# A change to a kernel

A Trainium2 kernel in Tile. Each change is traced through the code before it is run; then its result is given, and at the end why.

## The inputs

From the reference program:

~~~python
D_MODEL = 2048
BATCH = 1
SEQ = 256
DEPTH = 1
SSM_WIDTH = D_MODEL // 2
SSM_GROUP = 16
SSM_GROUPS = SSM_WIDTH // SSM_GROUP
SSM_STATE = 64
ATTN_WIDTH = D_MODEL - SSM_WIDTH
HEAD_DIM = 128
N_HEADS = ATTN_WIDTH // HEAD_DIM
DILATED_BRANCHES = ((128, 1), (512, 4), (2048, 16))
FFN_HIDDEN = ((8 * D_MODEL + 3 * 256 - 1) // (3 * 256)) * 256
IN_PROJ_WIDTH = SSM_WIDTH + 3 * ATTN_WIDTH
N_MOD = 6
DT_MIN = 1e-3
DT_MAX = 1e-1
NORM_EPS = 1e-6
MASK_VALUE = -1e30
GRID_W = 64
MEM_LEN = 256
EPS = 1e-6
NA_HEADS = 8
NA_HEAD_DIM = 128
NA_WIDTH = NA_HEADS * NA_HEAD_DIM
NA_ROWS_MAX = 8
NA_COLS = 16
MLA_HEADS = 8
MLA_Q_RANK = 512
MLA_KV_RANK = 256
MLA_NOPE_DIM = 128
MLA_ROPE_DIM = 64
MLA_V_DIM = 128
MLA_QK_DIM = MLA_NOPE_DIM + MLA_ROPE_DIM
MLA_WIDTH = MLA_HEADS * MLA_V_DIM
ROPE_THETA = 10000.0
Q_BLOCK = 128
D_MIX = NA_WIDTH + MLA_WIDTH
IN_WIDTH = 3 * NA_WIDTH + MLA_Q_RANK + MLA_KV_RANK + MLA_ROPE_DIM
X_HEADS = 4
X_HEAD_DIM = D_MODEL // X_HEADS
def setup_inputs(seed=0):
    out = dict(first_inputs(seed))
    for name, value in second_inputs(seed + 1).items():
        if name != "x":
            out[name + "_2"] = value
    return out
def setup_inputs(seed=0):
    import zlib
    import numpy as np
    out = dict(_drawn_inputs(seed))
    spreads = {}
    factors = {'norm1_w': 8.0,
     'ssm_a_re': 64.0,
     'ssm_a_im': 43.096,
     'ssm_log_dt': 60.272,
     'ssm_b_re': 60.352,
     'ssm_b_im': 64.0,
     'ssm_c_re': 60.232,
     'ssm_c_im': 64.0,
     'q_norm_w': 8.0,
     'k_norm_w': 8.0,
     'norm2_w': 7.186,
     'q_norm_2': 7.149,
     'kv_norm_2': 4.162,
     'na_out_norm_2': 5.143,
     'mla_out_norm_2': 5.336,
     'ln_mem_2': 8.0,
     'mem_norm_2': 8.0,
     'ln_ffn_2': 5.092,
     'final_norm_2': 8.068}
    for name, (base, spread) in spreads.items():
        noise = np.random.default_rng([zlib.crc32(name.encode()), seed]).standard_normal(out[name].shape)
        drawn = base * np.exp(spread * noise) if base else spread * noise
        out[name] = __import__('jax').numpy.asarray(drawn.astype(out[name].dtype))
    for name, factor in factors.items():
        out[name] = (out[name] * factor).astype(out[name].dtype)
    return out
~~~

## The kernel

This version passes the check below. Parts that the changes do not touch are left out, as marked.

~~~python
import math
from contextlib import ExitStack
import numpy as np
import concourse.bass as bass
import concourse.tile as tile
from concourse import mybir
from concourse.masks import make_identity
F32 = mybir.dt.float32
F32R = mybir.dt.float32r
AF = mybir.ActivationFunctionType
OP = mybir.AluOpType
AX = mybir.AxisListType
PSUM = bass.MemoryType.PSUM
DRAM = bass.MemoryType.DRAM
D = 2048
EPS = 1e-6
FG = 11
SECTIONS = ((0, 4), (4, 8), (8, 11))
NPAIR = 32
SP = 4
NSEC = NPAIR // SP
def _token_order():
    t = np.arange(256).reshape(2, 32, 4).transpose(0, 2, 1).reshape(256)
    return t
def _wtiles(w, cols=512):
    k, n = w.shape
    g = n // cols
    return np.ascontiguousarray(
        w.reshape(k // 512, 4, 128, g, cols).transpose(3, 0, 2, 1, 4))
def _pp(v):
    return np.ascontiguousarray(v.reshape(-1, 128).T)
def _vec_layout():
    names = (("c", 16), ("norm1_w", 16), ("norm2_w", 16), ("mem_norm_2", 16),
             ("ln_mix_2", 16), ("ln_mem_2", 16), ("ln_ffn_2", 16), ("q_norm_w", 1),
             ("k_norm_w", 1), ("q_norm_2", 4), ("kv_norm_2", 2), ("na_out_norm_2", 8),
             ("mla_out_norm_2", 8))
    out, o = {}, 0
    for n, k in names:
        out[n] = (o, k)
        o += k
    return out, o
VEC, NVEC = _vec_layout()
# ... lines 43 to 63 left out
def layout(inp):
# ... lines 65 to 77 left out
    a["w_out"] = _wtiles(g["w_out"][0])
# ... lines 79 to 102 left out
    def state(v):
        return v.reshape(32, 2, 64).transpose(1, 2, 0).reshape(128, 32)
    ldt = np.repeat(g["ssm_log_dt"][0].reshape(64, 1), 64, axis=1)
    dd = np.tile(g["ssm_d"][0].reshape(32, 32).T, (4, 1))
# ... lines 107 to 119 left out
def unlayout(o):
    t = o.reshape(4, 128, 2, 512).transpose(2, 1, 0, 3).reshape(256, 2048)
    out = np.empty((1, 256, 2048), t.dtype)
    out[0, _token_order()] = t
    return out
class Core:
    NU = 49
    NU2 = 11
    NR, NW = 4, 4
    def __init__(self, ctx, tc):
        self.tc, self.nc = tc, tc.nc
        nc = self.nc
        def pool(name, **k):
            return ctx.enter_context(tc.tile_pool(name=name, bufs=1, **k))
# ... lines 134 to 136 left out
        self.n = 0
        self.ident = self.const([128, 128], "ident")
        make_identity(nc, self.ident)
        self.ones = self.const([128, 128], "ones")
        nc.gpsimd.memset(self.ones, 1.0)
        self.mhalf = self.const([128, 8], "mhalf")
        nc.gpsimd.memset(self.mhalf, -0.5)
    def nm(self, p="t"):
        self.n += 1
        return f"{p}{self.n}"
    def const(self, shape, name):
        return self.cp.tile(list(shape), F32, name=name)
    def unit(self, shape=(128, 512), dtype=F32):
        return self.up.tile(list(shape), dtype, name=self.nm("u"), tag="u", bufs=self.NU)
    def small(self, n=8):
        m = 8 if n <= 8 else 32
        t = self.sp.tile([128, m], F32, name=self.nm("s"), tag=f"s{m}", bufs=24 if m == 8 else 12)
        return t[:, :n]
    def pg(self):
        return self.pp.tile([128, 2, 512], F32, name=self.nm("g"), tag="g", bufs=2)
    def pm(self, shape=(128, 512)):
        return self.pp.tile(list(shape), F32, name=self.nm("m"), tag="m", bufs=4)
    def raw(self, src):
        shape = list(src.shape)
        r = self.wp.tile(shape, F32, name=self.nm("r"), tag="r", bufs=self.NR)
        self.nc.sync.dma_start(r, src)
        return r
    def split_tile(self, r, shared):
        nc = self.nc
        cols = r.shape[-1]
        out = []
        for i in range(2):
            h = self.wp.tile([128, 2, cols], F32R, name=self.nm("h"), tag="h", bufs=self.NW)
            l = self.wp.tile([128, 2, cols], F32R, name=self.nm("l"), tag="l", bufs=self.NW)
            nc.scalar.activation(h, r[:, 2 * i:2 * i + 2], AF.Copy)
            e = nc.gpsimd if i < shared else nc.vector
            e.tensor_tensor(l, r[:, 2 * i:2 * i + 2], h.bitcast(F32), op=OP.subtract)
            out.append((h, l))
        return out
    def mm3(self, ps, acts, parts, first, last):
        nc = self.nc
        h, l = parts
        n = h.shape[-1]
        for k, (ah, al) in enumerate(acts):
            for t in range(2):
                s = slice(t * 128, (t + 1) * 128)
                nc.tensor.matmul(ps[:, t, :n], al[:, s], h[:, k], start=first and k == 0, stop=False)
                nc.tensor.matmul(ps[:, t, :n], ah[:, s], h[:, k], start=False, stop=False)
        for k, (ah, al) in enumerate(acts):
            for t in range(2):
                s = slice(t * 128, (t + 1) * 128)
                nc.tensor.matmul(ps[:, t, :n], ah[:, s], l[:, k], start=False,
                                 stop=last and k == len(acts) - 1)
    def tr4(self, src, k):
        ps = self.pm((128, 2, 256))
        for j in range(2):
            for t in range(2):
                self.nc.tensor.transpose(ps[:, j, t * 128:(t + 1) * 128],
                                         src[t][:, (k + j) * 128:(k + j + 1) * 128], self.ident)
        return ps
    def acts2(self):
        return self.unit((128, 2, 256), F32R), self.unit((128, 2, 256), F32R)
    def chunks(self, src, n=4, w=None, ab=None):
        nc = self.nc
        out = []
        for k in range(0, n, 2):
            ps = self.tr4(src, k)
            h, l = self.acts2()
            if w is None and ab is None:
                self.split(ps, h, l)
            for j in range(2):
                if w is not None:
                    self.split(ps[:, j], h[:, j], l[:, j], w(k + j))
                elif ab is not None:
                    a, b = ab(k + j)
                    f = self.up.tile([128, 256], F32, name=self.nm("f"), tag="f", bufs=3)
                    nc.scalar.activation(h[:, j], ps[:, j], AF.Identity, scale=a, bias=b)
                    nc.vector.tensor_scalar(f, ps[:, j], a, b, op0=OP.mult, op1=OP.add)
                    nc.vector.tensor_tensor(l[:, j], f, h[:, j].bitcast(F32), op=OP.subtract)
                out.append((h[:, j], l[:, j]))
        return out
    def split(self, ps, h, l, w=None):
        nc = self.nc
        if w is None:
            nc.scalar.activation(h, ps, AF.Copy)
            nc.vector.tensor_tensor(l, ps, h.bitcast(F32), op=OP.subtract)
        else:
            nc.scalar.activation(h, ps, AF.Copy, scale=w)
            nc.vector.scalar_tensor_tensor(l, ps, w, h.bitcast(F32), op0=OP.mult, op1=OP.subtract)
    def plain(self, src, w=1.0):
        out = []
        for k in (0, 2):
            ps = self.tr4(src, k)
            o = self.unit((128, 2, 256))
            self.nc.scalar.activation(o, ps, AF.Copy, scale=w)
            out.append(o)
        return out
    def sumsq(self, src, acc):
        n = src.shape[-1]
        j = self.up.tile([128, 512], mybir.dt.bfloat16, name=self.nm("j"), tag="junk", bufs=1)
        self.nc.scalar.activation(j[:, :n], src, AF.Square, accum_out=acc)
    def rstd(self, ss, n, width, out=None):
        nc = self.nc
        r = self.small(n) if out is None else out
        m = self.small(n)
        nc.vector.tensor_scalar(m, ss, 1.0 / width, EPS, op0=OP.mult, op1=OP.add)
        nc.gpsimd.tensor_tensor(r, m, self.mhalf[:, :n], op=OP.pow)
        return r
    def row_rstd(self, ss, out=None):
        t = self.small(2)
        self.nc.vector.tensor_reduce(t, ss, axis=AX.X, op=OP.add)
        return self.rstd(t, 2, float(D), out)
    def softmax(self, src, scale):
        nc = self.nc
        nm, sm, r = self.small(2), self.small(2), self.small(2)
        nc.vector.tensor_reduce(nm, src, axis=AX.X, op=OP.max, negate=True)
        if scale != 1.0:
            nc.vector.tensor_scalar(nm, nm, scale, None, op0=OP.mult)
        p = self.unit((128, 2, 256))
        for t in range(2):
            nc.scalar.activation(p[:, t], src[:, t], AF.Exp, bias=nm[:, t:t + 1], scale=scale,
                                 accum_out=sm[:, t:t + 1])
        nc.vector.reciprocal(r, sm)
        nc.gpsimd.tensor_tensor(p, p, r.unsqueeze(2).to_broadcast([128, 2, 256]), op=OP.mult)
        return p
    def flip(self, p):
        nc = self.nc
        ps = self.pm((128, 2, 256))
        for t in range(2):
            for s in range(2):
                nc.tensor.transpose(ps[:, s, t * 128:(t + 1) * 128], p[:, t, s * 128:(s + 1) * 128],
                                    self.ident)
        pt = self.unit((128, 2, 256))
        nc.scalar.activation(pt, ps, AF.Copy)
        return pt
    def values(self, ps, v, c, pt):
        for s in range(2):
            self.nc.tensor.matmul(ps, v[s][:, c * 128:(c + 1) * 128], pt[:, s], start=s == 0, stop=s == 1)
class Flow:
    def __init__(self, k):
        self.k = k
        self.order, self.fed, self.loaded = [], 0, []
        self.tasks = []
        self.ready = []
        self.main = None
        self.share, self.nth = (0,), 0
    def add(self, task, rate=1):
        self.tasks.append([task, rate, 0.0])
        return self.tasks[-1]
    def step(self):
        for e in list(self.tasks):
            e[2] += e[1]
            while e[2] >= 1:
                e[2] -= 1
                try:
                    next(e[0])
                except StopIteration:
                    self.tasks.remove(e)
                    break
    def until(self, cond):
        n = 0
        while not cond():
            self.step()
            n += 1
            assert n < 500, "nothing left that could bring it about"
    def feed(self, ahead):
        while self.fed < len(self.order) and len(self.loaded) < ahead:
            self.loaded.append(self.k.raw(self.order[self.fed][1]))
            self.fed += 1
    def run(self, main, other, tick):
        k = self.k
        next(main)
        for g in other.values():
            next(g)
        prev = None
        for kind, _ in self.order:
            self.feed(k.NR)
            r = self.loaded.pop(0)
            if kind != "w":
                other[kind].send(r)
                continue
            parts = k.split_tile(r, self.share[self.nth % len(self.share)])
            self.nth += 1
            if prev is not None:
                main.send(prev)
                self.step()
                tick()
            prev = parts
        try:
            main.send(prev)
        except StopIteration:
            pass
        self.until(lambda: not self.tasks)
def drain(s):
    for _ in s:
        pass
def pipeline(gens):
    live, gens = [], list(gens)
# ... lines 335 to 345 left out
class Ssm:
    def __init__(self, k, a, pool):
        self.k, self.a, self.pool = k, a, pool
        nc = k.nc
        self.p = pool.tile([128, 4, 32], F32, name="ssm_p")
        nc.sync.dma_start(self.p, a["ssm_p"])
        self.i32 = pool.tile([128, 32], F32, name="i32")
        nc.gpsimd.tensor_copy(self.i32, k.ident[:, 0:32])
        for q in range(1, 4):
            nc.gpsimd.tensor_tensor(self.i32, self.i32, k.ident[:, 32 * q:32 * q + 32], op=OP.add)
        self.sec = {}
        self.done = self.complete = -1
        self.late = None
    def params(self):
        k, nc = self.k, self.k.nc
        V = nc.vector
        NA = 7
        keep = lambda n: k.cp.tile([128, 32], F32, name=n)
        tmp = lambda: k.small(32)
        wide = lambda: k.up.tile([128, NA * 32], F32, name=k.nm("q"), tag="u", bufs=k.NU)
        def tt(a, b, op, out=None):
            o = (tmp if a.shape[-1] == 32 else wide)() if out is None else out
            V.tensor_tensor(o, a, b, op=op)
            return o
        def ts(a, s1, op0, s2=None, op1=None, out=None):
            o = (tmp if a.shape[-1] == 32 else wide)() if out is None else out
            if s2 is None:
                V.tensor_scalar(o, a, float(s1), None, op0=op0)
            else:
                V.tensor_scalar(o, a, float(s1), float(s2), op0=op0, op1=op1)
            return o
        def stt(a, s1, b, op0, op1):
            o = (tmp if a.shape[-1] == 32 else wide)()
            V.scalar_tensor_tensor(o, a, float(s1), b, op0=op0, op1=op1)
            return o
        are, aim, ldt = self.p[:, 0], self.p[:, 1], self.p[:, 2]
        base = k.cp.tile([128, 32], F32, name="base_e")
# ... lines 383 to 385 left out
        def exp(x):
            p = tmp()
            nc.gpsimd.tensor_tensor(p, base, x, op=OP.pow)
            c = ts(x, -100.0, OP.max, corr, OP.mult)
            c = tt(c, p, OP.mult)
            return tt(p, c, OP.add)
# ... lines 392 to 412 left out
        r2 = tt(r, r, OP.mult)
        yield
        def poly(cs):
            o = ts(r2, cs[0], OP.mult, cs[1], OP.add)
            for c in cs[2:]:
                o = tt(o, r2, OP.mult)
                o = ts(o, c, OP.add)
            return o
        f = math.factorial
        s = poly([1.0 / f(9), -1.0 / f(7), 1.0 / f(5), -1.0 / f(3)])
        s = tt(s, r2, OP.mult)
        s = tt(s, r, OP.mult)
        s = tt(s, r, OP.add)
        yield
        c = poly([-1.0 / f(10), 1.0 / f(8), -1.0 / f(6), 1.0 / f(4), -0.5])
        c = tt(c, r2, OP.mult)
        c = ts(c, 1.0, OP.add)
        yield
        ab = stt(kq, -1.0, kq, OP.mult, OP.max)
        ck = ts(ab, -1.0, OP.mult, 1.0, OP.add)
        sk = ts(ab, -1.0, OP.mult, 2.0, OP.add)
        sk = tt(sk, kq, OP.mult)
        sn = k.cp.tile([128, NA * 32], F32, name="sn")
        cs = k.cp.tile([128, NA * 32], F32, name="cs")
# ... lines 437 to 459 left out
    def prep(self, s):
        k, nc, pool = self.k, self.k.nc, self.pool
        G, A = nc.gpsimd, nc.scalar
# ... lines 463 to 465 left out
        def small():
            return pool.tile([128, 2, SP, 32], F32, name=k.nm("v"), tag="v32", bufs=3)
        def bb(x, n):
            return x[:, pr].unsqueeze(1).unsqueeze(3).to_broadcast([128, 2, SP, n])
        def cmul(o, a, b, n, conj=False):
            u, v = small()[:, :, :, :n], small()[:, :, :, :n]
            G.tensor_tensor(u, a, bb(b[0], n), op=OP.mult)
            G.tensor_tensor(v, a, bb(b[1], n), op=OP.mult)
            G.tensor_tensor(o[:, 0], u[:, 0], v[:, 1], op=OP.add if conj else OP.subtract)
            G.tensor_tensor(o[:, 1], u[:, 1], v[:, 0], op=OP.subtract if conj else OP.add)
        yield
        X = pool.tile([128, 2, SP, 4, 32], F32, name=k.nm("X"), tag="X", bufs=1)
        cmul(X[:, :, :, 3], bc[:, 0:2], self.z, 32)
        yield
        for j in (2, 1, 0):
            cmul(X[:, :, :, j], X[:, :, :, j + 1], self.abar, 32)
            if j == 2:
                self.finish()
            yield
        while self.done < s - 1:
            yield
        C = pool.tile([128, 2, SP, 5, 32], F32, name=k.nm("C"), tag="C", bufs=2)
        A.activation(C[:, 0, :, 0], bc[:, 2], AF.Copy)
        A.activation(C[:, 1, :, 0], bc[:, 3], AF.Copy, scale=-1.0)
        for j in range(4):
            cmul(C[:, :, :, j + 1], C[:, :, :, j], self.abar, 32, True)
            yield
        xt = [k.unit((128, SP, 128)) for _ in range(2)]
        for i in range(2):
            ps = k.pm((128, SP, 128))
            for j in range(SP):
                nc.tensor.transpose(ps[:, j], X[:, i, j].rearrange("p a b -> p (a b)"), k.ident)
            A.activation(xt[i], ps, AF.Copy)
        yield
        E = k.unit((128, 2, SP, 64))
# ... lines 501 to 514 left out
        T = k.unit((128, SP, 128))
# ... lines 516 to 520 left out
        self.late = (s, xt, C, T, E, m4, rep, dI)
    def finish(self):
        if self.late is None:
            return
        k, nc = self.k, self.k.nc
        s, xt, C, T, E, m4, rep, dI = self.late
        self.late = None
        ps = k.pm((128, SP, 4, 32))
        for j in range(SP):
            for i in range(2):
                nc.tensor.matmul(ps[:, j].rearrange("p a b -> p (a b)"),
                                 rep[i][:, j].rearrange("p a b -> p (a b)"),
                                 C[:, i, j, 0:4].rearrange("p a b -> p (a b)"), start=i == 0, stop=False)
            nc.tensor.matmul(ps[:, j, 0], k.ident, dI[:, j], start=False, stop=True)
        for q in range(4):
            r = slice(32 * q, 32 * q + 32)
            nc.scalar.activation(T[r, :, 32 * q:128].rearrange("p a (t c) -> p a t c", c=32),
                         ps[r, :, 0:4 - q], AF.Copy)
        self.sec[s] = (xt, C, T, E, m4)
    def run(self, s, u4, ytok):
        k, nc = self.k, self.k.nc
        V, G = nc.vector, nc.gpsimd
        xt, C, T, E, m4 = self.sec.pop(s)
        unit = lambda: k.unit((128, 2, SP, 64))
        S = k.pm((128, 2, SP, 64))
        for i in range(2):
            for q in range(SP):
                nc.tensor.matmul(S[:, i, q], xt[i][:, q], u4[:, q], start=True, stop=True)
        eb = [E[:, i].unsqueeze(1).to_broadcast([128, 2, SP, 64]) for i in range(2)]
        fl = lambda t: t.rearrange("p i a b -> p (i a b)")
        a, b, c = unit(), unit(), unit()
        V.tensor_tensor(a, S, eb[0], op=OP.mult)
        V.tensor_tensor(b, S, eb[1], op=OP.mult)
        V.tensor_tensor(a[:, 0], a[:, 0], b[:, 1], op=OP.add)
        V.tensor_tensor(a[:, 1], a[:, 1], b[:, 0], op=OP.subtract)
        V.tensor_tensor_scan(fl(b), fl(m4), fl(a), initial=0.0, op0=OP.mult, op1=OP.add)
        yield
        V.tensor_tensor(a, b, eb[0], op=OP.mult)
        V.tensor_tensor(c, b, eb[1], op=OP.mult)
        V.tensor_tensor(a[:, 0], a[:, 0], c[:, 1], op=OP.subtract)
        V.tensor_tensor(a[:, 1], a[:, 1], c[:, 0], op=OP.add)
        yield
        ps = k.pm((128, SP, 64))
        for q in range(SP):
            nc.tensor.matmul(ps[:, q], T[:, q], u4[:, q], start=True, stop=False)
            for i in range(2):
                nc.tensor.matmul(ps[:, q, 1:64], C[:, i, q, 1:5].rearrange("p a b -> p (a b)"),
                                 a[:, i, q, 0:63], start=False, stop=i == 1)
        self.done = s
        y4 = self.pool.tile([128, SP, 64], F32, name=k.nm("y"), tag="y4", bufs=2)
        nc.scalar.activation(y4, ps, AF.Gelu_apprx_tanh)
        yield
        for h in range(2):
            V.transpose(ytok[h].rearrange("p (a b) -> p a b", b=32), y4[:, :, 32 * h:32 * h + 32])
        self.complete = s
        yield
def build(ctx, tc, A, out):
    nc = tc.nc
    V, S, G, PE, SY = nc.vector, nc.scalar, nc.gpsimd, nc.tensor, nc.sync
    ctx.enter_context(tc.manual_schedule())
    k = Core(ctx, tc)
    fl = Flow(k)
    unit, keep = k.unit, lambda n, m=2: k.const([128, m], n)
    pool2 = []
    def unit2(shape=(128, 512)):
        return pool2[0].tile(list(shape), F32, name=k.nm("w"), tag="u2", bufs=k.NU2)
    vec = k.const([128, NVEC], "vec")
    S.dma_start(vec, A["vec"])
    mem = [[unit() for _ in range(2)] for _ in range(4)]
    def load_mem(gs):
        for g in gs:
            for t in range(2):
                SY.dma_start(mem[g][t], A["mem"][g][:, t])
    def v(n, i, m=1):
        return vec[:, VEC[n][0] + i:VEC[n][0] + i + m]
    W = fl.order
    def tiles(name, g, kbs):
        return [("w", A[name][g, kb]) for kb in kbs]
    def ada_tiles(*halves):
        return [("a", A["w_ada"][h, kb]) for h in halves for kb in range(8)]
    def mixed(ws, as_, lag=0):
        n, m = len(ws) - lag, len(as_)
        j = 0
        for i, w in enumerate(ws):
            W.append(w)
            while j < m and j * n < (i + 1) * m:
                W.append(as_[j])
                j += 1
        W.extend(as_[j:])
    R4 = range(4)
    mixed(sum([tiles("w_xk", g, R4) for g in R4] + [tiles("w_xv", g, R4) for g in R4], []),
          ada_tiles(2, 0, 3, 1), 3)
    PROJ = (("u", 0), ("q", 2), ("k", 4), ("v", 6), ("u", 1), ("q", 3), ("k", 5), ("v", 7))
    ADA = ada_tiles(4, 5, 8, 9, 6, 7)
    mixed(sum([tiles("w_in", g, R4) for _, g in PROJ], [])
          + sum([tiles("w_out", g, (2, 3)) for g in R4], [])
          + sum([tiles("w_glu", g, (0, 1)) for g in (0, 1)], [])
          + sum([tiles("w_out", g, (0, 1)) for g in R4], []), ADA, 3)
    def ffn_tiles(wg, wu, wd):
        ws = []
        for a, b in SECTIONS:
            for f in range(a, b):
                ws += tiles(wg, f, R4) + tiles(wu, f, R4)
            for g in R4:
                ws += tiles(wd, g, range(a, b))
        return ws
    f1 = ffn_tiles("wg1", "wu1", "wd1")
    mixed(f1[:32], ada_tiles(10, 11))
    W.extend(f1[32:])
    QKV = [(n, g) for g in (0, 1) for n in range(3)]
    for n, g in QKV[:3]:
        W.extend(tiles("w_qkv2", 2 * n + g, R4))
    W.extend(tiles("w_cq", 0, R4) + tiles("w_ckv", 0, R4))
    for n, g in QKV[3:]:
        W.extend(tiles("w_qkv2", 2 * n + g, R4))
    W.extend(tiles("w_ukv", 0, (0,)) + tiles("w_ukv", 1, (0,)))
    for g in (0, 2, 1):
        W.extend(tiles("w_uq", g, (0,)))
    for i in range(2):
        for g in R4:
            W.extend(tiles("w_out2", g, (2 * i, 2 * i + 1)))
    for g in R4:
        W.extend(tiles("w_xq", g, R4))
    XO = [(0, (0, 1, 2)), (1, (0, 1, 2)), (0, (3,)), (1, (3,)), (2, R4), (3, R4)]
    for g, kbs in XO:
        W.extend(tiles("w_xo", g, kbs))
    W.extend(ffn_tiles("wg2", "wu2", "wd2"))
    open_ps = {}
    def group(acts, done, kbs, key=None, first=True, last=True):
        ps = open_ps.pop(key) if not first else k.pg()
        for i, kb in enumerate(kbs):
            parts = yield
            fl.until(lambda: kb in acts)
            for j in range(2):
                k.mm3(ps, acts[kb][2 * j:2 * j + 2], parts[j], first and i == 0 and j == 0,
                      last and i == len(kbs) - 1 and j == 1)
        if last:
            fl.add(done(ps))
        else:
            open_ps[key] = ps
    def tok(ps, r=None, n=512):
        o = [unit() for _ in range(2)]
        for t in range(2):
            S.activation(o[t][:, :n], ps[:, t, :n], AF.Copy, scale=1.0 if r is None else r[:, t:t + 1])
        return o
    def row_stats(src, ss, g):
        for t in range(2):
            k.sumsq(src[t], ss[:, t, g:g + 1])
    new_ss = lambda name: k.const([128, 2, 4], name)
    x = [[None, None] for _ in R4]
    def load_x(g):
        for t in range(2):
            x[g][t] = unit()
            S.dma_start(x[g][t], A["x"][g][:, t])
    cond = k.const([128, 16], "cond")
    S.activation(cond, v("c", 0, 16), AF.Silu)
    cnt = k.const([128, 384], "cnt")
    rope = k.const([128, 2, 2, 32], "rope")
    wqk = k.const([128, 1], "wqk")
    V.tensor_tensor(wqk, v("q_norm_w", 0), v("k_norm_w", 0), op=OP.mult)
    V.tensor_scalar(wqk, wqk, 128.0 ** -0.5, None, op0=OP.mult)
    mk = [k.dp.tile([128, 4, 256], F32, name=f"mk{g}") for g in R4]
    mv = [k.dp.tile([128, 2, 512], F32, name=f"mv{g}") for g in R4]
    r_mem, r1 = keep("r_mem"), keep("r1")
    m_acts = {}
    ss_mem, ss1 = new_ss("ss_mem"), new_ss("ss1")
    def s_mem():
        for gs in ((0, 1), (2, 3)):
            load_mem(gs)
            for g in gs:
                m_acts[g] = k.chunks(mem[g], w=lambda j: v("mem_norm_2", 4 * g + j))
            fl.feed(1)
        yield
        for g in R4:
            row_stats(mem[g], ss_mem, g)
            if g % 2:
                yield
        mem.clear()
        k.row_rstd(ss_mem, r_mem)
    def keys(g):
        def done(ps):
            o = tok(ps, r_mem)
            yield
            kt = k.plain(o)
            yield
            for i in range(2):
                SY.dma_start(mk[g][:, 2 * i:2 * i + 2], kt[i])
        return done
    def vals(g):
        def done(ps):
            o = tok(ps, r_mem)
            yield
            for t in range(2):
                SY.dma_start(mv[g][:, t], o[t])
        return done
    md = {i: k.const([128, 16], f"mod{i}") for i in (0, 1, 3, 4)}
    gate = {2: [], 5: []}
    def s_ada():
        for h in (2, 0, 3, 1, 4, 5, 8, 9, 6, 7, 10, 11):
            acc = k.up.tile([128, 1024], F32, name=k.nm("acc"), tag="acc", bufs=2)
            G.memset(acc, 0.0)
            S.dma_start(acc[0:1], A["b_ada"][:, h * 1024:h * 1024 + 1024])
            for kb in range(8):
                r = yield
                for j in range(2):
                    V.scalar_tensor_tensor(acc, r[:, j], cond[:, 2 * kb + j:2 * kb + j + 1], acc,
                                           op0=OP.mult, op1=OP.add)
            fl.add(ada_end(h // 2, h % 2, acc))
        yield
    def ada_end(i, half, acc):
        if i in gate:
            yield
            for j in range(2):
                ps = k.pm()
                PE.matmul(ps, k.ones, acc[:, 512 * j:512 * j + 512], start=True, stop=True)
                row = (unit if i == 2 else unit2)()
                S.activation(row, ps, AF.Copy)
                gate[i].append(row)
            return
        yield
        ps = k.pm((128, 8))
        for j in range(8):
            PE.matmul(ps[:, j:j + 1], acc[:, j * 128:(j + 1) * 128], k.ones[:, 0:1], start=True, stop=True)
        o = md[i][:, 8 * half:8 * half + 8]
        if i in (1, 4):
            w = v("norm1_w" if i == 1 else "norm2_w", 8 * half, 8)
            V.scalar_tensor_tensor(o, ps, 1.0, w, op0=OP.add, op1=OP.mult)
        else:
            V.tensor_copy(o, ps)
        got.add((i, half))
        yield
    got = set()
    def scaled(g, r):
        xs = [unit() for _ in range(2)]
        for t in range(2):
            S.activation(xs[t], x[g][t], AF.Copy, scale=r[:, t:t + 1])
        return xs
    def modulate(xs, g, i):
        return k.chunks(xs, ab=lambda j: (md[i + 1][:, 4 * g + j:4 * g + j + 1],
                                          md[i][:, 4 * g + j:4 * g + j + 1]))
    acts1 = {}
    def s_norm1():
        for _ in range(8):
            yield
        for g in R4:
            load_x(g)
        S.dma_start(cnt, A["cnt1"])
        S.dma_start(rope, A["rope"].rearrange("p (a b c) -> p a b c", a=2, b=2))
        for _ in range(4):
            yield
        for g in R4:
            row_stats(x[g], ss1, g)
            yield
        k.row_rstd(ss1, r1)
        yield
        for g in R4:
            xs = scaled(g, r1)
            x[g] = [None, None]
            while (0, g // 2) not in got or (1, g // 2) not in got:
                yield
            acts1[g] = modulate(xs, g, 0)
            yield
    U4 = {}
    qT, kT, vt, rq = {}, {}, {}, {}
    def heads_rstd(o, out=None):
        ss = k.small(8)
        for t in range(2):
            for h in R4:
                k.sumsq(o[t][:, h * 128:(h + 1) * 128], ss[:, 4 * t + h:4 * t + h + 1])
        return k.rstd(ss, 8, 128.0, out)
    def done_u(g):
        def done(ps):
            o = tok(ps)
            for s in R4:
                u4 = unit((128, SP, 64))
                for t in range(2):
                    V.transpose(u4[:, :, 32 * t:32 * t + 32],
                                o[t][:, 128 * s:128 * s + 128].rearrange("p (a b) -> p a b", b=32))
                U4[4 * g + s] = u4
            yield
        return done
    def done_q(g):
        def done(ps):
            o = tok(ps)
            yield
            q = k.plain(o, wqk)
            rq[g] = heads_rstd(o, keep(f"rq{g}", 8))
            qT[2 * g], qT[2 * g + 1] = q
            yield
        return done
    def done_k(g):
        def done(ps):
            o = tok(ps)
            r = heads_rstd(o)
            yield
            for t in range(2):
                for h in R4:
                    ov = o[t][:, 128 * h:128 * h + 128]
                    S.activation(ov, ov, AF.Copy, scale=r[:, 4 * t + h:4 * t + h + 1])
            yield
            kT[2 * g], kT[2 * g + 1] = k.plain(o)
            yield
        return done
    def done_v(g):
        def done(ps):
            vt[g] = tok(ps)
            yield
        return done
    mix = {0: [], 1: [], 2: [], 3: []}
    mixed_acts = {}
    pair = {}
    def head1(h):
# ... lines 833 to 837 left out
        ps = k.pm((128, 384))
        PE.matmul(ps[:, 0:128], q[:, 0:128], kk[:, 0:128], start=True, stop=True)
        PE.matmul(ps[:, 128:384], q[:, 128:256], kk, start=True, stop=True)
        nm, sm, r = k.small(2), k.small(2), k.small(2)
        p = unit((128, 384))
        for t, c in enumerate(cols):
            V.scalar_tensor_tensor(p[:, c], ps[:, c], rq[h // 4][:, 4 * t + h % 4:4 * t + h % 4 + 1],
                                   b[:, c], op0=OP.mult, op1=OP.add)
            V.tensor_reduce(nm[:, t:t + 1], p[:, c], axis=AX.X, op=OP.max, negate=True)
            S.activation(p[:, c], p[:, c], AF.Exp, bias=nm[:, t:t + 1])
        yield
# ... lines 849 to 855 left out
        ps = k.pm((128, 384))
        for i in range(3):
            PE.transpose(ps[:, i * 128:(i + 1) * 128], p[:, i * 128:(i + 1) * 128], k.ident)
        pt = unit((128, 384))
        S.activation(pt, ps, AF.Copy)
        yield
        o = k.pm((128, 256))
        vv = [vt[h // 4][s][:, (h % 4) * 128:(h % 4 + 1) * 128] for s in range(2)]
        PE.matmul(o[:, 0:128], vv[0], pt[:, 0:128], start=True, stop=True)
        PE.matmul(o[:, 128:256], vv[0], pt[:, 128:256], start=True, stop=False)
        PE.matmul(o[:, 128:256], vv[1], pt[:, 256:384], start=False, stop=True)
        if h % 2 == 0:
            pair[0] = k.acts2()
        hh, ll = pair[0]
        k.split(o, hh[:, h % 2], ll[:, h % 2])
        mix[2 + h // 4].append((hh[:, h % 2], ll[:, h % 2]))
        if h % 4 == 3:
            mixed_acts[2 + h // 4] = mix[2 + h // 4]
        yield
    def s_heads1():
        for g in range(2):
            while g not in vt or 2 * g + 1 not in kT or 2 * g + 1 not in qT:
                yield
            yield from pipeline([head1(h) for h in range(4 * g, 4 * g + 4)])
    ssm_scope = ExitStack()
    ssm = Ssm(k, A, ssm_scope.enter_context(tc.tile_pool(name="ssm", bufs=1)))
    ytok = {}
    glu_acts = {}
    def s_prep():
        yield from ssm.params()
        for s in range(NSEC):
            yield from ssm.prep(s)
        for _ in range(3):
            yield
        ssm.finish()
    def s_run():
        for s in range(NSEC):
            while s not in U4 or s not in ssm.sec:
                yield
            if s % 4 == 0:
                ytok[s // 4] = [unit() for _ in range(2)]
            y = [ytok[s // 4][t][:, 128 * (s % 4):128 * (s % 4) + 128] for t in range(2)]
            yield from ssm.run(s, U4.pop(s), y)
            if s % 4 == 3:
                glu_acts[s // 4] = k.chunks(ytok[s // 4])
    def done_glu(g):
        def done(ps):
            m = [unit() for _ in range(2)]
            for t in range(2):
                S.activation(m[t], ps[:, t], AF.Sigmoid)
                V.tensor_tensor(m[t], m[t], ytok[g][t], op=OP.mult)
            yield
            mixed_acts[g] = k.chunks(m)
            if g == 1:
                ytok.clear()
            yield
        return done
    ss2, ss3 = new_ss("ss2"), new_ss("ss3")
    r2, r3 = keep("r2"), keep("r3")
    acts2, acts3 = {}, {}
    def add_gated(ps, g, i):
        for t in range(2):
            m = unit()
            V.tensor_tensor(m, ps[:, t], gate[i][g], op=OP.mult)
            V.tensor_tensor(x[g][t], x[g][t], m, op=OP.add)
    def out1(g, last):
        def done(ps):
            add_gated(ps, g, 2)
            if last:
                row_stats(x[g], ss2, g)
            yield
        return done
    def norm2():
        mixed_acts.clear()
        gate[2].clear()
        k.row_rstd(ss2, r2)
        for g in R4:
            acts2[g] = modulate(scaled(g, r2), g, 3)
            if g:
                yield
    def ffn(acts, rs, finish):
        for a, b in SECTIONS:
            hid = {}
            for f in range(a, b):
                sl = [unit2() for _ in range(2)]
                def done_g(ps, sl=sl):
                    for t in range(2):
                        S.activation(sl[t], ps[:, t], AF.Silu, scale=1.0 if rs is None else rs[:, t:t + 1])
                    yield
                def done_u(ps, sl=sl, f=f, hid=hid):
                    for t in range(2):
                        if rs is None:
                            V.tensor_tensor(sl[t], ps[:, t], sl[t], op=OP.mult)
                        else:
                            V.scalar_tensor_tensor(sl[t], ps[:, t], rs[:, t:t + 1], sl[t],
                                                   op0=OP.mult, op1=OP.mult)
                    yield
                    hid[f] = k.chunks(sl)
                    yield
                yield from group(acts, done_g, R4)
                yield from group(acts, done_u, R4)
            for g in R4:
                yield from group(hid, finish(g, b == FG), range(a, b))
            hid.clear()
    def fin1(g, last):
        def done(ps):
            add_gated(ps, g, 5)
            if last:
                row_stats(x[g], ss3, g)
                yield
                acts3[g] = k.chunks(x[g], w=lambda j: v("ln_mix_2", 4 * g + j))
                if g == 3:
                    k.row_rstd(ss3, r3)
                    gate[5].clear()
            yield
        return done
    q2T, k2T, v2 = {}, {}, {}
    def done_qkv(n, g):
        def done(ps):
            o = tok(ps, r3)
            yield
            if n == 2:
                v2[g] = o
            else:
                d = (q2T, k2T)[n]
                d[2 * g], d[2 * g + 1] = k.plain(o)
            yield
        return done
    def apply_rope(src, dst, nh, t):
        c = rope[:, 0, t].unsqueeze(1).to_broadcast([128, nh, 32])
        s = rope[:, 1, t].unsqueeze(1).to_broadcast([128, nh, 32])
        x1, x2 = src[:, :, 0:32], src[:, :, 32:64]
        a, b = unit2((128, nh, 32)), unit2((128, nh, 32))
        G.tensor_tensor(a, x1, c, op=OP.mult)
        G.tensor_tensor(b, x2, s, op=OP.mult)
        G.tensor_tensor(dst[:, :, 0:32], a, b, op=OP.subtract)
        a, b = unit2((128, nh, 32)), unit2((128, nh, 32))
        V.tensor_tensor(a, x1, s, op=OP.mult)
        V.tensor_tensor(b, x2, c, op=OP.mult)
        V.tensor_tensor(dst[:, :, 32:64], a, b, op=OP.add)
    lat = {}
    cq_acts = {}
    def done_cq(ps):
        o = tok(ps, r3)
        ss = k.small(2)
        for t in range(2):
            k.sumsq(o[t], ss[:, t:t + 1])
        lat["rq"] = k.rstd(ss, 2, 512.0, keep("r_cq"))
        yield
        cq_acts[0] = k.chunks(o, w=lambda j: v("q_norm_2", j))
        yield
# ... lines 1007 to 1019 left out
        ps = k.tr4([e.rearrange("p a b -> p (a b)") for e in kp], 0)
# ... lines 1021 to 1025 left out
        def done(ps):
            o = tok(ps, lat["rq"])
            if g == 2:
                d = [unit() for _ in range(2)]
                for t in range(2):
                    apply_rope(o[t].rearrange("p (a b) -> p a b", a=8),
                               d[t].rearrange("p (a b) -> p a b", a=8), 8, t)
                o = d
                yield
            yield
            a, b = k.plain(o)
            if g < 2:
                qnT[2 * g], qnT[2 * g + 1] = a, b
            else:
                qrT[0], qrT[1] = a, b
            yield
        return done
    def done_ukv(i, g):
        def done(ps):
            o = tok(ps, lat["rkv"])
            yield
            if i == 0:
                knT[2 * g], knT[2 * g + 1] = k.plain(o)
            else:
                v3[g] = o
            yield
        return done
# ... lines 1053 to 1055 left out
    def head_out(i, h, pt, vv, c, wname):
        ps = k.pm((128, 256))
# ... lines 1058 to 1068 left out
        else:
            s = k.up.tile([128, 256], F32, name=k.nm("f"), tag="f", bufs=3)
# ... lines 1071 to 1085 left out
        ps = k.pm((128, 2, 256))
# ... lines 1087 to 1097 left out
        ps = k.pm((128, 2, 256))
# ... lines 1099 to 1107 left out
    def s_heads2():
        for g in range(2):
            while g not in v2 or 2 * g + 1 not in k2T or 2 * g + 1 not in q2T:
                yield
            yield from pipeline([head_na(h) for h in range(4 * g, 4 * g + 4)])
        while 3 not in qnT or 1 not in qrT or 3 not in knT or 1 not in v3 or "kr" not in lat:
            yield
        yield from pipeline([head_mla(h) for h in range(8)])
# ... lines 1116 to 1119 left out
        def done(ps):
            while ("r", i) not in sq:
                yield
            for t in range(2):
                V.scalar_tensor_tensor(x[g][t], ps[:, t], sq["r", i][:, t:t + 1], x[g][t],
                                       op0=OP.mult, op1=OP.add)
            if i == 1:
                row_stats(x[g], ss4, g)
                yield
                acts4[g] = k.chunks(x[g], w=lambda j: v("ln_mem_2", 4 * g + j))
                if g == 3:
                    k.row_rstd(ss4, r4)
            yield
        return done
    def done_xq(h):
        def done(ps):
            kt = [unit((128, 2, 256)) for _ in range(2)]
            vv = [unit() for _ in range(2)]
            for i in range(2):
                S.dma_start(kt[i], mk[h][:, 2 * i:2 * i + 2])
                S.dma_start(vv[i], mv[h][:, i])
            o = tok(ps, r4)
            yield
            q = k.plain(o)
            yield
            ps = k.pm((128, 2, 256))
            for t in range(2):
                for c in R4:
                    PE.matmul(ps[:, t], q[c // 2][:, c % 2, t * 128:(t + 1) * 128], kt[c // 2][:, c % 2],
                              start=c == 0, stop=c == 3)
            p = k.softmax(ps, 512.0 ** -0.5)
            yield
            pt = k.flip(p)
            yield
            xa = []
            for n in range(2):
                o = k.pm((128, 2, 256))
                for c in range(2):
                    k.values(o[:, c], vv, 2 * n + c, pt)
                hh, ll = k.acts2()
                k.split(o, hh, ll)
                xa += [(hh[:, c], ll[:, c]) for c in range(2)]
            x_acts[h] = xa
            yield
        return done
    def out3(g):
        def done(ps):
            for t in range(2):
                V.tensor_tensor(x[g][t], ps[:, t], x[g][t], op=OP.add)
            row_stats(x[g], ss5, g)
            yield
            acts5[g] = k.chunks(x[g], w=lambda j: v("ln_ffn_2", 4 * g + j))
            if g == 3:
                k.row_rstd(ss5, r5)
            yield
        return done
    def fin2(g, last):
        def done(ps):
            for t in range(2):
                V.tensor_tensor(x[g][t], ps[:, t], x[g][t], op=OP.add)
            if last:
                row_stats(x[g], ss6, g)
            yield
        return done
    fn = []
    def main():
        prep = fl.add(s_prep(), 2)
        fl.add(s_norm1())
        yield from group(m_acts, keys(0), R4)
        fl.share = (1,)
        for g in (1, 2, 3):
            yield from group(m_acts, keys(g), R4)
        for g in R4:
            yield from group(m_acts, vals(g), R4)
        m_acts.clear()
        fl.share = (1, 0)
        prep[1] = 2.5
        fl.add(s_run())
        fl.add(s_heads1())
        done = {"u": done_u, "q": done_q, "k": done_k, "v": done_v}
        for n, g in PROJ:
            yield from group(acts1, done[n](g % 2), R4)
        acts1.clear()
        for g in R4:
            load_x(g)
        for g in R4:
            yield from group(mixed_acts, out1(g, False), (2, 3))
        fl.share = (1,)
        for g in range(2):
            yield from group(glu_acts, done_glu(g), (0, 1))
        glu_acts.clear()
        for g in R4:
            yield from group(mixed_acts, out1(g, True), (0, 1))
        fl.until(lambda: not fl.tasks)
        ssm_scope.close()
        pool2.append(ctx.enter_context(tc.tile_pool(name="pool2", bufs=1)))
        fl.share = (0,)
        fl.add(norm2())
        yield from ffn(acts2, None, fin1)
        acts2.clear()
        for n, g in QKV[:3]:
            yield from group(acts3, done_qkv(n, g), R4)
        fl.add(s_heads2())
        yield from group(acts3, done_cq, R4)
        yield from group(acts3, done_ckv, R4)
        for n, g in QKV[3:]:
            yield from group(acts3, done_qkv(n, g), R4)
        acts3.clear()
        for i in range(2):
            parts = yield
            fl.until(lambda: "ckv" in lat)
            for g in range(2):
                ps = k.pg()
                k.mm3(ps, lat["ckv"], parts[g], True, True)
                fl.add(done_ukv(i, g)(ps))
        for g in (0, 2, 1):
            yield from group(cq_acts, done_uq(g), (0,))
        for i in range(2):
            for g in R4:
                yield from group(y_acts, out2(i, g), (2 * i, 2 * i + 1))
        for g in R4:
            yield from group(acts4, done_xq(g), R4)
        acts4.clear()
        seen = set()
        for g, kbs in XO:
            last = 3 in kbs
            yield from group(x_acts, out3(g), kbs, g, g not in seen, last)
            seen.add(g)
        x_acts.clear()
        for g in R4:
            fn.append(unit2())
            S.dma_start(fn[g], A["fnorm"][:, 512 * g:512 * g + 512].to_broadcast([128, 512]))
        yield from ffn(acts5, r5, fin2)
    mem_task = s_mem()
    next(mem_task)
    fl.add(mem_task)
    fl.run(main(), {"a": s_ada()}, lambda: None)
    k.row_rstd(ss6, r6)
    for g in R4:
        for t in range(2):
            o = unit2()
            V.scalar_tensor_tensor(o, x[g][t], r6[:, t:t + 1], fn[g], op0=OP.mult, op1=OP.mult)
            SY.dma_start(out[g][:, t], o)
def kernel(**inputs):
# ... lines 1264 to 1268 left out
    for name, a in arrays.items():
        aps[name] = nc.dram_tensor(f"in_{name}_dram", a.shape, mybir.dt.from_np(a.dtype),
                                   kind="ExternalInput").ap()
    out = nc.dram_tensor("out_0_dram", (4, 128, 2, 512), F32, kind="ExternalOutput").ap()
# ... lines 1273 to 1279 left out
~~~

## The check

Each version is built for the chip and then run in the instruction-level simulator with its race detector on. The run must end, and the outputs must be finite and agree with the reference within bounds. A version can fail by a data race, a semaphore race, a deadlock, NaN or inf, wrong values, a read of memory that it has not written, or a refusal by the build. The simulator fills memory that was never written with NaN and refuses most reads of bytes that still belong to an earlier tile. Tile gives a tile its slot at its first write; tiles of one tag take their slots in the order in which the code first writes them, while other ready work may be reordered; a deadlock over slots is found when the kernel is built.

## Change 1, to the kernel above

~~~diff
--- before.py
+++ after.py
@@ -187,20 +187,23 @@
                 s = slice(t * 128, (t + 1) * 128)
                 nc.tensor.matmul(ps[:, t, :n], ah[:, s], l[:, k], start=False,
                                  stop=last and k == len(acts) - 1)
-    def tr4(self, src, k):
+    def tr4(self, src, k, dg=None):
         ps = self.pm((128, 2, 256))
         for j in range(2):
             for t in range(2):
-                self.nc.tensor.transpose(ps[:, j, t * 128:(t + 1) * 128],
-                                         src[t][:, (k + j) * 128:(k + j + 1) * 128], self.ident)
+                o, i = ps[:, j, t * 128:(t + 1) * 128], src[t][:, (k + j) * 128:(k + j + 1) * 128]
+                if dg is None:
+                    self.nc.tensor.transpose(o, i, self.ident)
+                else:
+                    self.nc.tensor.matmul(o, i, dg[t], start=True, stop=True)
         return ps
     def acts2(self):
         return self.unit((128, 2, 256), F32R), self.unit((128, 2, 256), F32R)
-    def chunks(self, src, n=4, w=None, ab=None):
+    def chunks(self, src, n=4, w=None, ab=None, dg=None):
         nc = self.nc
         out = []
         for k in range(0, n, 2):
-            ps = self.tr4(src, k)
+            ps = self.tr4(src, k, dg)
             h, l = self.acts2()
             if w is None and ab is None:
                 self.split(ps, h, l)
@@ -479,9 +482,8 @@
         yield
         for j in (2, 1, 0):
             cmul(X[:, :, :, j], X[:, :, :, j + 1], self.abar, 32)
-            if j == 2:
-                self.finish()
-            yield
+            yield
+        self.finish()
         while self.done < s - 1:
             yield
         C = pool.tile([128, 2, SP, 5, 32], F32, name=k.nm("C"), tag="C", bufs=2)
@@ -553,12 +555,13 @@
         V.tensor_tensor(b, S, eb[1], op=OP.mult)
         V.tensor_tensor(a[:, 0], a[:, 0], b[:, 1], op=OP.add)
         V.tensor_tensor(a[:, 1], a[:, 1], b[:, 0], op=OP.subtract)
+        yield
         V.tensor_tensor_scan(fl(b), fl(m4), fl(a), initial=0.0, op0=OP.mult, op1=OP.add)
-        yield
         V.tensor_tensor(a, b, eb[0], op=OP.mult)
         V.tensor_tensor(c, b, eb[1], op=OP.mult)
         V.tensor_tensor(a[:, 0], a[:, 0], c[:, 1], op=OP.subtract)
         V.tensor_tensor(a[:, 1], a[:, 1], c[:, 0], op=OP.add)
+        yield
         yield
         ps = k.pm((128, SP, 64))
         for q in range(SP):
@@ -569,6 +572,7 @@
         self.done = s
         y4 = self.pool.tile([128, SP, 64], F32, name=k.nm("y"), tag="y4", bufs=2)
         nc.scalar.activation(y4, ps, AF.Gelu_apprx_tanh)
+        yield
         yield
         for h in range(2):
             V.transpose(ytok[h].rearrange("p (a b) -> p a b", b=32), y4[:, :, 32 * h:32 * h + 32])
@@ -613,7 +617,7 @@
     PROJ = (("u", 0), ("q", 2), ("k", 4), ("v", 6), ("u", 1), ("q", 3), ("k", 5), ("v", 7))
     ADA = ada_tiles(4, 5, 8, 9, 6, 7)
     mixed(sum([tiles("w_in", g, R4) for _, g in PROJ], [])
-          + sum([tiles("w_out", g, (2, 3)) for g in R4], [])
+          + sum([tiles("w_out", g, (kb,)) for kb in (2, 3) for g in R4], [])
           + sum([tiles("w_glu", g, (0, 1)) for g in (0, 1)], [])
           + sum([tiles("w_out", g, (0, 1)) for g in R4], []), ADA, 3)
     def ffn_tiles(wg, wu, wd):
@@ -685,12 +689,13 @@
     m_acts = {}
     ss_mem, ss1 = new_ss("ss_mem"), new_ss("ss1")
     def s_mem():
-        for gs in ((0, 1), (2, 3)):
-            load_mem(gs)
-            for g in gs:
-                m_acts[g] = k.chunks(mem[g], w=lambda j: v("mem_norm_2", 4 * g + j))
-            fl.feed(1)
-        yield
+        load_mem((0, 1))
+        fl.feed(1)
+        load_mem((2, 3))
+        for g in R4:
+            m_acts[g] = k.chunks(mem[g], w=lambda j: v("mem_norm_2", 4 * g + j))
+            if g:
+                yield
         for g in R4:
             row_stats(mem[g], ss_mem, g)
             if g % 2:
@@ -738,6 +743,7 @@
                 gate[i].append(row)
             return
         yield
+        yield
         ps = k.pm((128, 8))
         for j in range(8):
             PE.matmul(ps[:, j:j + 1], acc[:, j * 128:(j + 1) * 128], k.ones[:, 0:1], start=True, stop=True)
@@ -755,8 +761,8 @@
         for t in range(2):
             S.activation(xs[t], x[g][t], AF.Copy, scale=r[:, t:t + 1])
         return xs
-    def modulate(xs, g, i):
-        return k.chunks(xs, ab=lambda j: (md[i + 1][:, 4 * g + j:4 * g + j + 1],
+    def modulate(xs, g, i, dg=None):
+        return k.chunks(xs, dg=dg, ab=lambda j: (md[i + 1][:, 4 * g + j:4 * g + j + 1],
                                           md[i][:, 4 * g + j:4 * g + j + 1]))
     acts1 = {}
     def s_norm1():
@@ -889,15 +895,25 @@
             yield
         ssm.finish()
     def s_run():
-        for s in range(NSEC):
-            while s not in U4 or s not in ssm.sec:
-                yield
-            if s % 4 == 0:
-                ytok[s // 4] = [unit() for _ in range(2)]
-            y = [ytok[s // 4][t][:, 128 * (s % 4):128 * (s % 4) + 128] for t in range(2)]
-            yield from ssm.run(s, U4.pop(s), y)
-            if s % 4 == 3:
-                glu_acts[s // 4] = k.chunks(ytok[s // 4])
+        live, s = [], 0
+        while live or s < NSEC:
+            for e in list(live):
+                try:
+                    next(e)
+                except StopIteration:
+                    live.remove(e)
+            if s < NSEC and s in U4 and s in ssm.sec and len(live) < 2:
+                if s % 4 == 0:
+                    ytok[s // 4] = [unit() for _ in range(2)]
+                y = [ytok[s // 4][t][:, 128 * (s % 4):128 * (s % 4) + 128] for t in range(2)]
+                live.append(ssm.run(s, U4.pop(s), y))
+                next(live[-1])
+                s += 1
+            for i in range(2):
+                if ssm.complete >= 4 * i + 3 and i not in glu_acts:
+                    yield
+                    glu_acts[i] = k.chunks(ytok[i])
+            yield
     def done_glu(g):
         def done(ps):
             m = [unit() for _ in range(2)]
@@ -913,14 +929,14 @@
     ss2, ss3 = new_ss("ss2"), new_ss("ss3")
     r2, r3 = keep("r2"), keep("r3")
     acts2, acts3 = {}, {}
-    def add_gated(ps, g, i):
+    def add_gated(ps, g, i, e=V):
         for t in range(2):
             m = unit()
             V.tensor_tensor(m, ps[:, t], gate[i][g], op=OP.mult)
-            V.tensor_tensor(x[g][t], x[g][t], m, op=OP.add)
+            e.tensor_tensor(x[g][t], x[g][t], m, op=OP.add)
     def out1(g, last):
         def done(ps):
-            add_gated(ps, g, 2)
+            add_gated(ps, g, 2, V if last else G)
             if last:
                 row_stats(x[g], ss2, g)
             yield
@@ -929,8 +945,11 @@
         mixed_acts.clear()
         gate[2].clear()
         k.row_rstd(ss2, r2)
+        dg = [unit2((128, 128)) for _ in range(2)]
+        for t in range(2):
+            V.tensor_scalar(dg[t], k.ident, r2[:, t:t + 1], None, op0=OP.mult)
         for g in R4:
-            acts2[g] = modulate(scaled(g, r2), g, 3)
+            acts2[g] = modulate(x[g], g, 3, dg)
             if g:
                 yield
     def ffn(acts, rs, finish):
@@ -1193,7 +1212,7 @@
             yield from group(m_acts, vals(g), R4)
         m_acts.clear()
         fl.share = (1, 0)
-        prep[1] = 2.5
+        prep[1] = 3
         fl.add(s_run())
         fl.add(s_heads1())
         done = {"u": done_u, "q": done_q, "k": done_k, "v": done_v}
@@ -1202,8 +1221,9 @@
         acts1.clear()
         for g in R4:
             load_x(g)
-        for g in R4:
-            yield from group(mixed_acts, out1(g, False), (2, 3))
+        for kb in (2, 3):
+            for g in R4:
+                yield from group(mixed_acts, out1(g, False), (kb,))
         fl.share = (1,)
         for g in range(2):
             yield from group(glu_acts, done_glu(g), (0, 1))
~~~

### Trace

1. The diff, in order.
- `tr4`, `chunks`: optional `dg`; a matmul against `dg[t]` into tag m PSUM instead of a transpose.
- `prep`: `self.finish()` moves from after j == 2 to after the loop.
- `Ssm.run`: yields move or are added around the scan, the second rotation and y4.
- `w_out` kb 2, 3: list order becomes kb-major; `main` groups become single-kb.
- `s_mem`: loads first, one `feed(1)`, `chunks` per g with `if g: yield`.
- `ada_end`: one more yield before the mod columns.
- `modulate`: passes `dg`.
- `s_run`: up to two live `ssm.run` generators; touches ytok, U4, sec, glu_acts.
- `add_gated`: the x add may go to GpSimd.
- `norm2`: two [128,128] tag u2 tiles, diag(r2); reads x[g] directly.
- `prep[1]`: 2.5 becomes 3.

2. `dg`. `matmul(o, i, dg[t])` gives i.T @ diag(r2). With i as [token, channel], the output is [channel, token] scaled by the token's r2, the value that `scaled` followed by a transpose gave. The Trainium skill's TensorE page states `lhsT.T @ rhs`. Both operands are F32 in SBUF and the output is 128 columns of one bank. `V.tensor_scalar(dg[t], k.ident, r2...)` writes all 128 columns before `modulate`. The x tiles were written by `load_x` and the out1 adds. Closed.

3. `prep` and `finish`. Does anything wait for a section that is never finished? For section s, `finish()` publishes s-1 before `while self.done < s - 1`. Run(s-1) can therefore start and set `self.done = s - 1`. For s = 0, done = -1 and the loop is not entered. For s = 7, `s_prep` calls `ssm.finish()` after three yields. C has 2 buffers: C(s) is first written when the matmuls of run(s-1) have already been emitted, so C(s-2) has no later reader. Closed.

4. `s_run` with two generators. sec[s+1] is published only in prep(s+2), after done >= s, so run(s+1) begins once run(s) has emitted its output matmuls and y4. Overlap covers only the tail of run(s): two y4 tiles for two buffers. The oldest generator is advanced first, so `complete` rises in order. For i = 0, `complete >= 3` follows the V.transpose of section 3, then one yield, then `chunks(ytok[0])`. Sections 4 to 7 write ytok[1]. Moving the scan past a yield leaves it after a's writes, and b is rewritten by the scan before `V.tensor_tensor(a, b, ...)`. Closed.

5. `w_out` order. The list gives kb 2 for g 0..3, then kb 3 for g 0..3; `main` loops kb outside g with `(kb,)`. The shapes and pairing match, and each partial sum is gated and added to x[g], which is linear. On GpSimd, `x[g][t], x[g][t], m` are SBUF tiles; the PSUM read stays on Vector. Closed.

6. `ada_end` has one more yield. A new acc tile comes after 8 "a" items, and acc has 2 buffers, so the reader of the old tile must be emitted before the acc two halves later. With 32 "a" items over 29 "w" items there are about seven steps per half. Closed.

7. `s_mem`. Who writes r_mem before its first reader? The writer is `k.row_rstd(ss_mem, r_mem)`, the last line of `s_mem`. The reader is `o = tok(ps, r_mem)`, the first line of `keys(g)`'s `done`. Both are emitted by generators, so steps must be counted.

8. The generator by hand. `next(mem_task)` before `fl.run` emits chunks for g = 0 (no yield) and g = 1, then stops at the yield. After that:
- step 1: chunks g = 2, yield;
- step 2: chunks g = 3, yield;
- step 3: row_stats 0 and 1, yield at g = 1;
- step 4: row_stats 2 and 3, yield at g = 3;
- step 5: `mem.clear()`, `k.row_rstd(ss_mem, r_mem)`.

9. The driver by hand. In `Flow.run`, the first "w" item only sets prev. Each later one does `main.send(prev)` and then `self.step()`. "a" items do `other[kind].send(r)` with no step.
- w1 arrives: send(w0), kb 0 in m_acts; step 1.
- w2: send(w1), kb 1 present; step 2.
- w3: send(w2), kb 2 present since step 1; step 3.
- w4: send(w3), kb 3 present since step 2; the group ends with `fl.add(done(ps))`, and `main` goes on to the next group's yield; step 4.

10. Could `fl.until(lambda: kb in acts)` add steps? Each condition is already true at its send, so it adds none. `fl.feed` does not step. The count stays four.

11. Inside step 4 the task list is [mem_task, prep, norm1, keys(0) done]. The new entry has rate 1 and credit 0.0, so it becomes 1.0 and `next` runs in this step. mem_task emits row_stats 2 and 3 and yields. Then keys(0) runs `tok(ps, r_mem)`: `S.activation(o[t], ps[:, t], AF.Copy, scale=r[:, t:t+1])` with r = r_mem. The write of r_mem is emitted in step 5.

12. Is r_mem written anywhere else? `r_mem, r1 = keep("r_mem"), keep("r1")` only makes a [128, 2] tile in the const pool, with no memset. The other users are the `tok(ps, r_mem)` calls, which are reads. In the earlier code the tail needed three steps (rows 0-1, rows 2-3, rstd), so r_mem was emitted in step 3, before step 4. The two added yields move it to step 5.

13. Does dependency tracking repair this? It orders a read after writes traced before it; the write traced later becomes a write after the read. The ScalarE activation therefore reads r_mem bytes that nothing has written. The left-out lines do not touch this: `pipeline`, `prep` and `params` run in other tasks, and neither driver nor `s_mem` is cut.

14. Weighing. Steps 2 to 6 close. The reading of r_mem one step before its writer holds on every schedule, because it is fixed by the emission order, and it occurs in the first group of the kernel. The forecast is a refused read of never-written memory at the scale operand of keys(0)'s `tok`. NaN in mk would be its consequence if the read were let through.

Verdict before the run: it reads memory that it has not written, or goes out of bounds (chance of passing: 4 in 100).

### Result

The version read memory that it had not written, or went out of bounds.

~~~text
RuntimeError: Attempt to read data for sbuf tensor r_mem_108 (id: 22) accessed memory that's uninitialized
~~~

## Trying a fix

Steps 7 to 13 found it: the message's `r_mem_108` is the tile from `keep("r_mem")`, read in step 4 and written in step 5. A repair must hold `keys` until `s_mem` ends; waiting on `mem` keeps the added yields and needs no step count.

~~~diff
--- before.py
+++ after.py
@@ -705,4 +705,6 @@
     def keys(g):
         def done(ps):
+            while mem:
+                yield
             o = tok(ps, r_mem)
             yield
~~~

`mem.clear()` and `row_rstd` run with no yield between them, so an empty `mem` means the write of `r_mem` is emitted within that advance. `mem_task` precedes keys(0) in the task list, so `tok` follows in step 5. One of two tag g PSUM buffers is held a step longer; the third group starts only after w8. `vals` comes far later. The remaining risk is a hidden fault in the later edits, such as `s_run` or `finish`. Chance of passing: 85 in 100.

The patched version passed the check.

The run confirms that `while mem: yield` cures the fault: `tok` now follows the write of `r_mem`. The patched version was not run on a chip. The patch delays the evacuation of keys(0) by one step and undoes no line of the change. Dropping `if g % 2: yield` in `s_mem` would also mend the order, since the write would come in step 3, giving up that spacing. So the try's sentence that a repair must hold `keys` until `s_mem` ends is too strict. No run tested the other hunks alone.

## Why change 1 failed

The deciding rule comes from the code: generator order fixes program order, and a writer traced later cannot feed an earlier read. Before the change only the step count protected this `tok`, since the writer came in step 3. A chip would be harmed (not run): the keys would be scaled by whatever those bytes held.

The trace in hindsight. The forecast was right. Steps 8 to 11 decided it, and both counts hold on recount. Step 4 has one false statement: "sec[s+1] is published only in prep(s+2)". Section 7 is published by the last `ssm.finish()` in `s_prep`, as step 3 itself says; the order claimed still holds, because prep(7) has waited for done >= 6. Steps 3 and 4 rest partly on left-out lines of `prep`, where `rep`, `m4` and `dI` are likely made. The failing run says little by itself of the other hunks beyond that they build, but the patched version keeps them, so the check accepts them together. The trace named no second fault, and none showed.

To carry over. When a change adds, removes or moves yields in a generator task that writes or reads a tile shared with another task, find what puts the write before the first read in program order. It is a condition that holds the reader back, or the reader's task being added only after the write is emitted, or, where there is neither, the scheduler steps to the write and to the read, which must then be counted.
